# A change to a kernel

A Trainium2 kernel in raw Bass. Each change is traced through the code before it is run; then its result is given, and at the end why.

## The inputs

From the reference program:

~~~python
D_MODEL = 1024
BATCH = 1
SEQ = 256
DEPTH = 1
HEAD_DIM = 64
DILATED_GROUPS = ((128, 1), (512, 4), (2048, 16))
N_DIL = len(DILATED_GROUPS)
HEADS_PER_GROUP = 8
N_ATTN_HEADS = N_DIL * HEADS_PER_GROUP
ATTN_WIDTH = N_ATTN_HEADS * HEAD_DIM
ATTN_OUT_WIDTH = HEADS_PER_GROUP * HEAD_DIM
ATTN_BLOCK = 128
N_REL_BUCKETS = 32
REL_MAX_DISTANCE = 2048
D_INNER = 2 * D_MODEL
SSM_HEAD_DIM = 64
N_SSM_HEADS = D_INNER // SSM_HEAD_DIM
N_SSM_GROUPS = 4
HEADS_PER_SSM_GROUP = N_SSM_HEADS // N_SSM_GROUPS
D_STATE = 128
CONV_WIDTH = 4
SSD_CHUNK = 128
XBC_WIDTH = D_INNER + 2 * N_SSM_GROUPS * D_STATE
N_BRANCHES = 2
D_FF = -(-8 * D_MODEL // (3 * 256)) * 256
IN_PROJ_WIDTH = 3 * ATTN_WIDTH + D_INNER + XBC_WIDTH + N_SSM_HEADS + N_BRANCHES * D_MODEL
EPS = 1e-6
DEPTH_2 = 4
GRID_W = 64
CTX_LEN = 256
N_MIXERS = 3
D_FF_2 = 4 * D_MODEL
GLA_HEADS = 4
GLA_KEY_DIM = D_MODEL // 2
GLA_VAL_DIM = D_MODEL
GLA_DK = GLA_KEY_DIM // GLA_HEADS
GLA_DV = GLA_VAL_DIM // GLA_HEADS
def setup_inputs(seed=0):
    out = dict(first_inputs(seed))
    for name, value in second_inputs(seed + 1).items():
        if name != "x":
            out[name + "_2"] = value
    return out
def setup_inputs(seed=0):
    import zlib
    import numpy as np
    out = dict(_drawn_inputs(seed))
    spreads = {}
    factors = {'norm1_w': 2.782,
     'conv_b': 3.427,
     'ssm_norm_w': 4.72,
     'norm2_w': 3.795,
     'g_norm_mix_2': 5.091,
     'g_norm_mlp_2': 3.401,
     'gla_b_g_2': 4.261,
     'gla_g_head_2': 8.0,
     'conv_b_pw1_2': 43.289,
     'conv_b_dw_2': 37.326,
     'conv_ln_g_2': 43.538,
     'conv_ln_b_2': 178.795,
     'conv_b_pw2_2': 64.0,
     'attn_g_q_2': 28.379,
     'attn_g_k_2': 25.991,
     'd_skip': 2.9}
    for name, (base, spread) in spreads.items():
        noise = np.random.default_rng([zlib.crc32(name.encode()), seed]).standard_normal(out[name].shape)
        drawn = base * np.exp(spread * noise) if base else spread * noise
        out[name] = __import__('jax').numpy.asarray(drawn.astype(out[name].dtype))
    for name, factor in factors.items():
        out[name] = (out[name] * factor).astype(out[name].dtype)
    return out
~~~

## The kernel

This version passes the check below. Parts that the changes do not touch are left out, as marked.

~~~python
from contextlib import ExitStack
import numpy as np
import concourse.bass as bass
from concourse import mybir
F32 = mybir.dt.float32
F32R = mybir.dt.float32r
ALU = mybir.AluOpType
ACT = mybir.ActivationFunctionType
AX = mybir.AxisListType
P = 128
D = 1024
KC = D // P
S = 256
T2 = 2 * S
# ... lines 15 to 17 left out
RAW = 4
SPL = 2
MODU = 24
# ... lines 21 to 25 left out
TOGETHER = 6
COND = 2 * (TOGETHER - 1)
HD = 64
# ... lines 29 to 45 left out
GH = 4
# ... lines 47 to 53 left out
def layout(items):
    at, n = {}, 0
    for name, w in items:
        at[name] = (n, w)
        n += w
    return at, n
VEC, NVEC = layout([
# ... lines 61 to 115 left out
class Role:
    def __init__(self, eng, sems):
        self.eng, self.sems, self.n = eng, sems, {}
    def value(self, key):
        return self.n.get(key, 0)
    def next(self, name, k=1, key=None):
        key = key or "w " + name
        self.n[key] = self.n.get(key, 0) + k
        return self.sems[name], self.value(key)
    def made(self, name, k=1):
        self.n["m " + name] = self.n.get("m " + name, 0) + k
        return self.sems[name], k
    def answered(self, made, taken):
        return self.sems[taken], self.value("m " + made)
    def own(self, name):
        return self.sems[name], self.value("m " + name)
SEMS = (["raw_loaded%d" % i for i in range(RAW)] + [
    "first_loaded", "params_loaded", "tables_loaded", "x_loaded", "ctx_loaded", "first_summed", "rel_table", "rel_stored", "rel_loaded0", "rel_loaded1", "wg2_loaded",
# ... lines 134 to 139 stand in the diff
    "y_gated", "gates_used", "dt_abs", "dt_log", "dta_ready", "sums_ready", "xs_turned", "xs_taken", "b_turned", "b_taken",
    "toend_in", "toend_exp", "toend_ready", "state_ready", "state_taken", "cb_ready", "cb_taken",
    "spread_ready", "gap_ready", "decay_ready", "spread_exp", "mix_ready", "y_ready", "y_taken",
    "zg_ready", "z_ready", "zlog_ready", "cum_ready", "expb_ready", "gaps_ready", "kd_exp", "kd_ready",
    "kdt_ready", "kdt_taken", "att_ready", "att_taken", "s_ready", "s_taken", "o_ready", "o_taken", "osq_ready",
# ... lines 145 to 147 left out
def unit_plan():
# ... lines 149 to 164 left out
    for i in range(LAYERS):
        if i % 3 == 0:
            run(("gla_g1", i // 3), 1)
# ... lines 168 to 171 left out
        elif i % 3 == 1:
            run("pw1", 8)
            run("pw2", 4)
        else:
            run("att_k", 2)
# ... lines 177 to 218 left out
def together(m):
    first = MODU // TOGETHER
# ... lines 221 to 230 left out
def places(ring):
    split = [p for p, (what, k) in enumerate(ring) if not is_mod(what)]
    plain = [p for p, (what, k) in enumerate(ring) if is_mod(what)]
    at = {}
# ... lines 235 to 247 left out
    b.raw = [sb(ctx, f"raw{i}", [P, KC, UC]) for i in range(RAW)]
    b.whi = [sb(ctx, f"whi{i}", [P, KC, UC], F32R) for i in range(SPL)]
    b.wlo = [sb(ctx, f"wlo{i}", [P, KC, UC], F32R) for i in range(SPL)]
    b.x = sb(ctx, "x", [P, KC, T2])
    b.part = [sb(ctx, f"part{i}", [P, T2]) for i in range(4)]
    b.rstd = sb(ctx, "rstd", [P, T2])
# ... lines 254 to 258 left out
    b.small = sb(ctx, "small", [P, 64])
# ... lines 260 to 266 left out
            b.bias = [sb(st, "bias", [P, 2 * NG, S])[:], b.x[:, 0:2 * NG, S:T2]]
# ... lines 268 to 291 left out
    b.xn = [sb(ctx, f"xn{n}", [P, KC, T2], F32R) for n in ("hi", "lo")]
# ... lines 293 to 321 left out
    b.bank = [ctx.enter_context(nc.psum_tensor(f"bank{i}", [P, 512], F32)) for i in range(8)]
# ... lines 323 to 328 left out
def inverses_of(b, j, first, tiles):
    o = first + 2 * tiles * (j % 2)
    return b.small[:, o:o + 2 * tiles].rearrange("p (q o) -> p q o", o=2)
# ... lines 332 to 351 left out
    return S if i == LAYERS - 1 else T2
def decay_buffers(b, h, d):
    if (h, d) == (0, 1):
        return [b.silu[:, KC - 1 - n, :] for n in range(5)]
    return [a[:] for a in b.part] + [b.rstd[:]]
# ... lines 357 to 362 stand in the diff
PAIR_STEPS = [(j, qt) for j in range(QH // 2) for qt in (0, 2, 1, 3)]
SCORE_BANKS, TURNED_BANKS, VALUE_BANKS = ((0, 1), (6, 7)), (4, 5), (2, 3)
def turns_by(n):
    return 3 * ((n + 1) // 2) + 2 * ((n + 1) % 2)
def turned_exps(b, n, odd):
# ... lines 368 to 370 left out
def sums_of(b, j):
    o = 48 * (j % 2)
    return b.small[:, o:o + 8].rearrange("p (q o) -> p q o", o=2)
def loads(nc, b, dram, R, sp):
    o, w = CST["ones"]
# ... lines 376 to 380 left out
    split, plain, at = places(ring)
    vector = vector_plan()
    for pos in range(len(ring)):
        if pos >= RAW:
            before = pos - RAW
            if is_mod(ring[before][0]):
                sp.wait_ge(R.sems["mod_rows"], plain.index(before) + 1)
            else:
                sp.wait_ge(R.sems["lo_ready"], split.index(before) + 1)
        sp.dma_start(b.raw[pos % RAW][:].rearrange("p k n -> p (k n)"), wall[pos]) \
            .then_inc(R.sems[f"raw_loaded{pos % RAW}"], 16)
        for block in loaded_behind(*ring[pos]):
            n = vector.index(block)
            if block[1] == 0:
                sp.wait_ge(R.sems["chunk_taken"], 2 * at[("mlp_in", block[0][1] - 1), 0] + 2)
# ... lines 396 to 399 left out
        if pos == 1:
# ... lines 401 to 412 left out
def products(nc, b, R, pe, ring):
    mm = nc.tensor.matmul
    g = {"chunks": 0, "unit": 0, "norms": 0, "mods": 0}
    split, plain, at = places(ring)
    bank = b.bank
    cst = lambda name: b.cst[:, CST[name][0]:CST[name][0] + CST[name][1]]
    ident, ones, tri = cst("ident"), cst("ones"), cst("tri")
    def three(out, w, x, first, last):
        (wh, wl), (xh, xl) = w, x
        mm(out, wh, xh, start=first, stop=False)
        mm(out, wh, xl, start=False, stop=False)
        return mm(out, wl, xh, start=False, stop=last)
    def unit(x, t, kc=KC, k0=0, tokens_out=False, fresh=False, single=False,
# ... lines 426 to 428 left out
        for c in range(1 if single else 2):
# ... lines 430 to 446 left out
            last.then_inc(*R.made("chunk_ready", both))
# ... lines 448 to 451 left out
    def first_units(x, tokens, kc=KC, tail=4, single=False):
        columns = [(n, c) for n in range(2) for c in range(1 if single and not n else 2)]
        made = lambda n: 2 if single and not n else 1
        first = g["unit"]
# ... lines 456 to 466 left out
        for m, (n, c) in enumerate(columns):
# ... lines 468 to 471 left out
            last.then_inc(*R.made("chunk_ready", made(n)))
# ... lines 473 to 475 left out
    def slow_unit(x, t):
        s = g["unit"] % SPL
        pe.wait_ge(*R.next("lo_ready"))
        for c in range(2):
            R.next("chunk_taken")
            pe.wait_ge(R.sems["chunk_taken"], g["chunks"] - 1)
            for k in range(KC):
                last = three(bank[2 + c][:, 0:t], [w[s][:, k, c * P:(c + 1) * P] for w in (b.whi, b.wlo)],
                             [h[:, k, 0:t] for h in x], k == 0, k == KC - 1)
                if k == KC - 1:
                    last.then_inc(*R.made("chunk_ready"))
# ... lines 487 to 490 left out
    def mods(layer, n, bank_of_sums, first):
        for _ in range(n):
            m = g["mods"]
            pos = plain[m]
# ... lines 495 to 504 left out
            pe.wait_ge(R.sems[f"raw_loaded{pos % RAW}"], 16 * (pos // RAW + 1))
# ... lines 506 to 520 left out
    def group_sums(n):
# ... lines 522 to 525 left out
        for j in range(VGROUP):
            last = mm(bank[6][32 * j:32 * j + 32, :], one, b.modacc[:, done % 2, j, :, :].rearrange("p a n -> p (a n)"),
                      start=(n == 0), stop=(n == VGROUPS - 1))
        last.then_inc(*R.made("group_summed"))
    def group_turn():
# ... lines 531 to 533 left out
        for q in range(VW // P):
            last = mm(out[:, :, q, :], b.heads[:, q * P:(q + 1) * P], cst("heads"), start=True, stop=True)
        last.then_inc(*R.made("group_ready"))
    def stage(n, x, t, fresh=False, beside=None, between=None, ahead=0, **kw):
        for k in range(n):
            what, number = ring[split[g["unit"] - max(ahead - k, 0)]]
            if k >= ahead:
                unit(x, t, fresh=fresh and k == 0, between=between and (lambda: between(k)), **kw)
# ... lines 542 to 554 left out
    def column_sums(t):
        pe.wait_ge(*R.next("stat_read"))
        g["norms"] += 1
        for c in range(KC):
            pe.wait_ge(*R.next("square_ready"))
            mm(bank[4][:, 0:t], ones, b.part[c % 4][:, 0:t], start=(c == 0), stop=(c == KC - 1)) \
                .then_inc(*R.made("first_summed" if c < KC - 1 else "sum_ready"))
    def keep_on(n, out):
        for _ in range(n):
            mm(out[:, :], ones, cst("restart"), start=True, stop=True)
    def norm_sum(t, n=KC, within=None):
        if g["norms"]:
# ... lines 567 to 577 stand in the diff
        mm(bank[4][:, 0:S], ones, b.part[c % 4][:, 0:S], start=(c == 0), stop=(c == KC - 1)) \
            .then_inc(*R.made("first_summed" if c < KC - 1 else "sum_ready"))
    g["norms"] += 1
    stage(6, b.xn1, S, fresh=True)
    pe.wait_ge(R.sems["params_loaded"], 48)
    pe.wait_ge(R.sems["tables_loaded"], 32)
    pe.wait_ge(R.sems["stat_read"], 1)
    for gr in range(NG):
        last = mm(bank[(4, 6, 7)[gr]][0:GROUP_HEADS, 0:384], b.relb[:, gr * GROUP_HEADS:(gr + 1) * GROUP_HEADS],
# ... lines 587 to 589 left out
    stage(6, b.xn1, S, tokens_out=True)
    pe.wait_ge(R.sems["chunk_taken"], 2 * at["z"])
    pe.wait_ge(R.sems["mod_taken"], 1)
    def beside(before):
        for k in range(8):
            s = g["unit"] % SPL
            pe.wait_ge(*R.next("lo_ready"))
            for c in range(2):
                if k:
                    pe.wait_ge(R.sems["fill_taken"], before + 2 * k + c - 1)
                for r in range(KC):
                    last = three(bank[2 + c][:, 0:S], [w[s][:, r, c * P:(c + 1) * P] for w in (b.whi, b.wlo)],
                                 [h[:, r, 0:S] for h in b.xn1], r == 0, r == KC - 1)
                    if r == KC - 1:
                        last.then_inc(*R.made("chunk_ready"))
# ... lines 605 to 608 left out
            g["unit"] += 1
# ... lines 610 to 627 left out
    def values(n):
        j, qt = PAIRS[n]
        pe.wait_ge(R.sems["turned_taken"], sum(len(turned_groups(q)) for _, q in PAIRS[:n + 1]))
        if qt == 0 and j:
            pe.wait_ge(R.sems["part_ready"], KC + j)
# ... lines 633 to 679 left out
    stage(4, b.ao, S, kc=4, fresh=True)
    stage(12, b.xn1, S)
    stage(1, b.xn1, S, tokens_out=True)
    pe.wait_ge(R.sems["chunk_taken"], 2 * at["gates"])
# ... lines 684 to 717 left out
    def group_sum(gr):
        pe.wait_ge(*R.next("square_ready", 2))
        pe.wait_ge(*R.next("stat_read"))
# ... lines 721 to 724 left out
        last.then_inc(*R.made("sum_ready"))
# ... lines 726 to 766 left out
    stage(1, b.big, S, fresh=True)
    group_sum(3)
    stage(3, b.big, S)
    stage(4, b.big, S, k0=KC, fresh=True)
    stage(4, b.big, S, fresh=True)
# ... lines 772 to 774 left out
        stage(n, b.xn1, S, fresh=(p == 0))
        stage(4, b.big, S, kc=n, fresh=True)
# ... lines 777 to 811 left out
        behind_norm(i, 0, T2, (T2, asked(i)), single=True)
        pe.wait_ge(R.sems["wg2_loaded"], 16 * (i // 3 + 1))
        pe.wait_ge(R.sems["chunk_taken"], 2 * at[("gla_qk", i // 3)])
        stage(2, b.xn, asked(i), beside=first_gates, ahead=1)
        stage(2, b.xn, T2)
        stage(4, b.xn, T2, tokens_out=True, beside=first_weights)
# ... lines 818 to 909 left out
        stage(8, b.xn, T2, between=join_before, beside=depthwise_before, ahead=2)
# ... lines 911 to 929 left out
    def attention():
# ... lines 931 to 993 left out
        stage(2, b.xn, T2, beside=heads_before, ahead=2)
        stage(1, b.xn, T2, tokens_out=True, beside=lambda k: heads_before(2))
        stage(4, b.xn, T2, beside=lambda k: heads_before(3 + k))
        pe.wait_ge(R.sems["chunk_taken"], 2 * at["att_out"])
# ... lines 998 to 1016 left out
        stage(4, b.xn, T2, fresh=True)
# ... lines 1018 to 1051 left out
def splits_and_functions(nc, b, R, act, ring):
    fn = nc.scalar.activation
    g = {"unit": 0, "taken": 0, "part": 0}
    blocks, plain, at = places(ring)
    bank = b.bank
    def tables():
        nc.scalar.preload_act_table_set("natural_log_exp_and_others")
    def split():
        u = g["unit"]
        pos = blocks[u]
        act.wait_ge(R.sems[f"raw_loaded{pos % RAW}"], 16 * (pos // RAW + 1))
        if u >= SPL:
            act.wait_ge(*R.next("chunk_ready", 2, "hl_free"))
        nc.scalar.copy(b.whi[u % SPL][:], b.raw[pos % RAW][:]).then_inc(*R.made("hi_ready"))
        g["unit"] += 1
    def part(dst, src=None, width=None, by_chunk=None):
        if by_chunk is None:
            act.wait_ge(*R.next("part_ready"))
        else:
            act.wait_ge(R.sems["chunk_taken"], by_chunk)
        src = b.part[g["part"] % 4][:, 0:width] if src is None else src
        nc.scalar.copy(dst, src).then_inc(*R.made("part_hi"))
        g["part"] += 1
    def chunk():
        act.wait_ge(*R.next("chunk_ready", 1, "evac"))
    def room():
        act.wait_ge(R.sems["chunk_taken"], R.value("evac") + (-2))
    def stage(n, body=None, last=False, ahead=False, skip=-1, made=0):
        for k in range(n):
            if not (last and k == n - 1) and not (ahead and k == (1 if n > 1 else -1)) and k != skip and k >= made:
                split()
            if body is None:
                R.n["evac"] = R.n.get("evac", 0) + 2
            else:
                body(k)
            g["taken"] += 1
    def bank_of(c):
        return bank[2 * (g["taken"] % SPL) + c]
# ... lines 1090 to 1096 stand in the diff
                R.n["evac"] += 1
                act.wait_ge(R.sems["chunk_taken"], R.value("evac"))
                square(2 * k + c, b.x[:, 2 * k + c, 0:t], t)
# ... lines 1100 to 1108 stand in the diff
            .then_inc(*R.made("stat_read"))
        act.wait_ge(*R.own("stat_read"))
        fn(b.rstd[:, 0:t], b.rstd[:, 0:t], ACT.Exp, scale=-0.5).then_inc(*R.made("rstd_ready"))
    tables()
    act.wait_ge(R.sems["dve_step"], 1)
    act.wait_ge(R.sems["x_loaded"], 16)
    for c in range(KC):
        if c >= 4:
            act.wait_ge(*R.next("first_summed"))
        fn(b.part[c % 4][:, 0:S], b.x[:, c, 0:S], ACT.Square).then_inc(*R.made("square_ready"))
    R.next("first_summed", 3)
    rstd_of(S, D)
    split()
    for c in range(KC):
        part(b.xn1[0][:, c, :], width=S)
    act.wait_ge(R.sems["params_loaded"], 48)
    cv = VEC["c"][0]
    fn(b.small[:, 0:16], b.vec[:, cv:cv + 16], ACT.Sigmoid).then_inc(*R.made("gate_ready"))
    stage(18)
    def z_column(c):
        chunk()
        nc.scalar.copy(b.z[:, 2 * (g["taken"] - at["z"]) + c, :], bank[2 + c][:, 0:S]).then_inc(*R.made("fill_taken"))
    def copy_normaliser():
        act.wait_ge(*R.next("norm_ready"))
        nc.scalar.copy(b.sg[0][:, 0:S], bank[5][:, S:T2]).then_inc(*R.made("norm_copied"))
    tables()
    for n, (j, qt) in enumerate(PAIRS):
        nk = P * (qt + 1)
        split()
        act.wait_ge(*R.next("neg_max"))
        for odd in range(2):
            col = 2 * (n % 2) + odd
            L = b.logits[n % 2][:, odd, :, 0:nk]
            fn(L, L, ACT.Exp, bias=b.small[:, 20 + col:21 + col],
               accum_out=b.small[:, 24 + col:25 + col]) \
# ... lines 1144 to 1154 left out
    def conv_in(k):
# ... lines 1156 to 1162 left out
        for c in range(2):
            n, w, bias = 2 * (k % 2) + c, VEC["conv_w"][0] + 4 * (2 * k + c) + 3, VEC["conv_b"][0] + 2 * k + c
# ... lines 1165 to 1181 left out
    fn(b.dt[:, 7, 0, :], b.vec[:, al:al + SSM_HEADS], ACT.Exp).then_inc(*R.made("act_step"))
    ab = b.dt[:, 1, :, :]
    fn(ab, ab, ACT.Exp, scale=-1.0).then_inc(*R.made("act_step"))
    act.wait_ge(*R.own("act_step"))
    fn(ab, ab, ACT.Ln, bias=1.0).then_inc(*R.made("dt_log"))
    def gate_column(j):
        chunk()
        nc.scalar.copy(gates_of(b, j // 2)[:, j % 2, :], bank[2 + j % 2][:, 0:S]).then_inc(*R.made("fill_taken"))
        if j % 2 and j < 15:
            split()
    def decays_of(n):
# ... lines 1193 to 1196 left out
        for h in range(4):
            head = quad * 4 + h
            last = fn(b.gap[n % 2][:, h, :], bank[5 + n % 2][:, h * P:(h + 1) * P], ACT.Relu, scale=-1.0,
                      bias=b.dt[:, 4, ct, head:head + 1])
# ... lines 1201 to 1204 left out
        fn(b.gap[n % 2][:], b.gap[n % 2][:], ACT.Exp, scale=-1.0).then_inc(*R.made("decay_ready"))
    def group_squares(gr):
        act.wait_ge(R.sems["y_gated"], 10 + 2 * gr)
        for c in range(2):
            fn(b.part[2 + c][:].rearrange("p (a t) -> p a t", t=S), b.xs[:, 4 * gr + 2 * c:4 * gr + 2 * c + 2, :],
               ACT.Square).then_inc(*R.made("square_ready"))
    def group_rstd(gr):
        r = b.rstd[:, (gr % 2) * S:(gr % 2 + 1) * S]
        act.wait_ge(*R.next("sum_ready"))
        fn(r, bank[7][:, 0:S], ACT.Ln, bias=b.small[:, 63:64], scale=4.0 / DI).then_inc(*R.made("stat_read"))
        act.wait_ge(*R.own("stat_read"))
        fn(r, r, ACT.Exp, scale=-0.5).then_inc(*R.made("rstd_ready"))
    def group_halves(gr):
        act.wait_ge(*R.next("part_ready", 4))
        nc.scalar.copy(b.big[0][:, 4 * gr:4 * gr + 4, :], b.xs[:, 4 * gr:4 * gr + 4, :]).then_inc(*R.made("part_hi", 4))
# ... lines 1220 to 1223 left out
    fn(b.dt[:, 6, 0, :], b.dt[:, 6, 0, :], ACT.Exp).then_inc(*R.made("toend_exp"))
# ... lines 1225 to 1240 left out
    split()
# ... lines 1242 to 1244 left out
    split()
# ... lines 1246 to 1248 left out
    def branches(k):
        R.n["evac"] += 2
        for c in range(2):
# ... lines 1252 to 1254 left out
            else:
                part(b.big[0][:, 2 * (k - 4) + c, :], width=S)
    stage(8, branches, made=2)
    stage(4, taken_squares(S))
    tables()
    rstd(S, D, ahead=False)
    for c in range(KC):
        part(b.xn1[0][:, c, :], width=S)
    for n in (8, 8, 6):
        def ffn(k):
# ... lines 1265 to 1267 left out
            R.n["evac"] += 1
            part(b.big[0][:, k, :], width=S, by_chunk=R.value("evac"))
        stage(n, ffn)
        stage(4, taken_squares(S) if n == 6 else None)
    tables()
# ... lines 1273 to 1286 stand in the diff
            for c in range(2):
                chunk()
                room()
                fn(b.sg[c][:, 0:t], bank_of(c)[:, 0:t], ACT.Sigmoid).then_inc(*R.made("gate_ready"))
        return body
    def gla(i, t):
        last_layer = i == LAYERS - 1
        def log_gate(h, d):
            z, ab, eb, enb, cum = decay_buffers(b, h, d)
            act.wait_ge(*R.next("z_ready"))
            fn(ab, z, ACT.Abs).then_inc(*R.made("act_step"))
            act.wait_ge(*R.own("act_step"))
            fn(ab, ab, ACT.Exp, scale=-1.0).then_inc(*R.made("act_step"))
            act.wait_ge(*R.own("act_step"))
            fn(ab, ab, ACT.Ln, bias=1.0).then_inc(*R.made("zlog_ready"))
        def decays(h, d):
            z, ab, eb, enb, cum = decay_buffers(b, h, d)
            act.wait_ge(*R.next("cum_ready"))
            fn(eb, cum, ACT.Exp, scale=1.0 / 16).then_inc(*R.made("expb_ready"))
            fn(enb[:, 0:asked(i)], cum[:, 0:asked(i)], ACT.Exp, scale=-1.0 / 16).then_inc(*R.made("expb_ready"))
            act.wait_ge(*R.next("gaps_ready"))
            fn(z, z, ACT.Exp, scale=1.0 / 16).then_inc(*R.made("kd_exp"))
        def turned(h, d):
            act.wait_ge(*R.next("kdt_ready"))
            nc.scalar.copy(turned_keys(b, h, d), bank[5][:].rearrange("p (a t) -> p a t", t=P)) \
                .then_inc(*R.made("kdt_taken"))
        def output_norm(h, half):
            act.wait_ge(*R.next("o_ready"))
            at = 4 * h + 2 * half
            for tt in range(2):
                fn(b.modrow[:], bank[6 + half][:, tt * DV:(tt + 1) * DV], ACT.Square,
                   accum_out=b.small[:, at + tt:at + tt + 1]).then_inc(*R.made("act_step"))
                act.wait_ge(*R.own("act_step"))
            fn(b.small[:, 16 + at:18 + at], b.small[:, at:at + 2], ACT.Ln, bias=b.small[:, 63:64], scale=1.0 / DV) \
                .then_inc(*R.made("act_step"))
            act.wait_ge(*R.own("act_step"))
            fn(b.small[:, 32 + at:34 + at], b.small[:, 16 + at:18 + at], ACT.Exp, scale=-0.5) \
# ... lines 1324 to 1327 left out
        def gated_parts(c, n, waits):
            for fc in range(c, c + n):
                act.wait_ge(*R.next("ot_taken", waits if fc == c else 1))
                nc.scalar.copy(b.xn[0][:, fc, 0:t], b.silu[:, fc, 0:t]).then_inc(*R.made("part_hi"))
# ... lines 1332 to 1342 left out
        stage(1, ahead=True)
# ... lines 1344 to 1375 left out
        stage(4, taken_squares(t), ahead=True)
    def conv():
        def glu(k):
# ... lines 1379 to 1384 left out
            fn(b.sg[0][:], bank_of(1)[:], ACT.Sigmoid, bias=b.vec[:, bg:bg + 1]).then_inc(*R.made("gate_ready"))
            if k:
                strips(k - 1)
        def strips(k):
            act.wait_ge(*R.next("strips_ready"))
            for r in range(4):
                nc.scalar.copy(b.strip[r][:], bank[4 + r][:]).then_inc(*R.made("strips_taken"))
# ... lines 1392 to 1395 left out
        stage(8, glu, ahead=True)
# ... lines 1397 to 1401 left out
        fn(b.nmean[:], bank[5][:], ACT.Copy, scale=1.0 / D).then_inc(*R.made("mean_taken"))
        act.wait_ge(R.sems["part_lo"], R.value("m part_hi"))
        for c in range(KC):
# ... lines 1405 to 1407 left out
            fn(b.part[c % 4][:], b.dw[:, c, :], ACT.Square).then_inc(*R.made("square_ready"))
        R.next("first_summed", 3)
        rstd_of(T2, D)
        for c in range(KC):
            act.wait_ge(*R.next("ln_ready"))
            if c >= 4:
                act.wait_ge(R.sems["part_lo"], R.value("m part_hi") + (-3))
            src = b.part[g["part"] % 4]
            fn(src[:], b.dw[:, c, :], ACT.Silu, bias=b.vec[:, VEC["ln_b"][0] + c:VEC["ln_b"][0] + c + 1]) \
                .then_inc(*R.made("act_step"))
            act.wait_ge(*R.own("act_step"))
            nc.scalar.copy(b.xn[0][:, c, :], src[:]).then_inc(*R.made("part_hi"))
            g["part"] += 1
        stage(4, taken_squares(T2), ahead=True)
        tables()
    def attention():
        def head_rstd(u):
            for n, c in enumerate(HEADS_OF_BLOCK[u]):
# ... lines 1426 to 1431 left out
                fn(b.sg[n][:], b.sg[n][:], ACT.Exp, scale=-0.5).then_inc(*R.made("rstd_ready"))
        def head_squares(u):
            if u:
                head_rstd(u - 1)
            for n, c in enumerate(HEADS_OF_BLOCK[u]):
                R.n["evac"] += 1
                act.wait_ge(R.sems["chunk_taken"], R.value("evac"))
                fn(b.part[n][:], b.aqk[:, c, :], ACT.Square).then_inc(*R.made("head_squares"))
            if not HEADS_OF_BLOCK[u]:
                R.n["evac"] += 2
        def exponent(n):
# ... lines 1443 to 1447 left out
            for odd in range(2):
                col = 2 * (n % 2) + odd
                fn(b.prob[n % 2][odd][:, 0:nk], bank[SCORE_BANKS[n % 2][odd]][:, 0:nk], ACT.Exp,
                   bias=b.small[:, 20 + col:21 + col], scale=HD ** -0.5,
                   accum_out=sums_of(b, j)[:, qt, odd:odd + 1]).then_inc(*R.made("exp_ready"))
        def copy_normaliser():
            act.wait_ge(*R.next("norm_ready"))
            nc.scalar.copy(normaliser_of(b), bank[TURNED_BANKS[1]][:]).then_inc(*R.made("norm_copied"))
        stage(2, head_squares, ahead=True)
# ... lines 1457 to 1469 left out
    for i in range(LAYERS):
        t = S if i == LAYERS - 1 else T2
        if i == 0:
            act.wait_ge(R.sems["ctx_loaded"], 16)
            act.wait_ge(R.sems["part_lo"], R.value("m part_hi"))
            for c in range(KC):
# ... lines 1476 to 1478 left out
                fn(b.part[c % 4][:], b.x[:, c, :], ACT.Square).then_inc(*R.made("square_ready"))
            R.next("first_summed", 3)
            split()
            rstd_of(T2, D)
        else:
            rstd(T2, D)
# ... lines 1485 to 1491 left out
        rstd(t, D, ahead=paired(i, 1))
        operand_parts(i, 1, t)
        def hidden(k):
# ... lines 1495 to 1498 left out
            for c in range(2):
                n = R.value("evac") + (c - 1)
                part(b.hid[0][:, 2 * k + c, 0:t], width=t, by_chunk=n)
        for p in range(4):
            stage(4, hidden, ahead=(p == 0 and paired(i, 1)))
            stage(4, taken_squares(T2) if p == 3 and i < LAYERS - 1 else None, last=(p == 3 and i == LAYERS - 1))
def halves_and_mixes(nc, b, R, pool, ring, dram):
    tt = nc.gpsimd.tensor_tensor
    g = {"part": 0}
    split, plain, at = places(ring)
    def part(hi, lo, src=None, width=None):
        pool.wait_ge(*R.next("part_hi"))
        src = b.part[g["part"] % 4][:, 0:width] if src is None else src
        tt(lo, src, hi, ALU.subtract).then_inc(*R.made("part_lo"))
        g["part"] += 1
    def sum_squares(t, n=KC):
        total = b.part[2][:, 0:t]
        for c in range(1, n - 1):
            pool.wait_ge(*R.next("square_ready", 2 if c == 1 else 1))
            if c > 1:
                pool.wait_ge(*R.own("square_summed"))
# ... lines 1520 to 1525 stand in the diff
    def parts(n, pair, t):
        for c in range(n):
            part(pair[0][:, c, 0:t], pair[1][:, c, 0:t], width=t)
    R.next("square_ready", KC)
    parts(KC, b.xn1, S)
# ... lines 1531 to 1534 left out
    for j in range(GROUP_HEADS // 2):
# ... lines 1536 to 1538 left out
        pool.dma_start(b.bias[j % 2], window).then_inc(R.sems[f"rel_loaded{j % 2}"], 16)
        if j == 3:
            part(b.ao[0][:, 0, 0:S], b.ao[1][:, 0, 0:S], width=S)
    for c in range(1, 4):
        part(b.ao[0][:, c, 0:S], b.ao[1][:, c, 0:S], width=S)
    R.next("square_ready", 2 * SSM_G)
# ... lines 1545 to 1548 left out
    for n in (8, 8, 6):
        parts(n, b.big, S)
    sum_squares(S)
    for i in range(LAYERS):
        t = S if i == LAYERS - 1 else T2
        if i == 0:
# ... lines 1555 to 1560 stand in the diff
            pool.dma_start(b.wg2[:], dram["wg2"][i // 3]).then_inc(R.sems["wg2_loaded"], 16)
            for c in range(KC):
                part(b.xn[0][:, c, 0:t], b.xn[1][:, c, 0:t], src=b.silu[:, c, 0:t])
        elif i % 3 == 1:
            pool.wait_ge(R.sems["part_lo"], g["part"])
            for k in range(KC):
# ... lines 1567 to 1575 left out
                    tt(b.nmean[:], b.dw[:, k, :], b.dw[:, 0, :] if k == 1 else b.nmean[:], ALU.add) \
                        .then_inc(*R.made("mean_summed"))
            R.next("square_ready", KC)
            parts_elsewhere(KC)
        else:
            pool.wait_ge(R.sems["chunk_taken"], 2 * at["att_k"] + 2)
# ... lines 1582 to 1587 stand in the diff
def vectors(nc, b, R, dve, ring):
    ttn, sct, stt, cp = nc.vector.tensor_tensor, nc.vector.tensor_scalar, nc.vector.scalar_tensor_tensor, \
        nc.vector.tensor_copy
    g = {"unit": 0, "taken": 0, "part": 0, "rows": 0}
    blocks, plain, at = places(ring)
    bank = b.bank
# ... lines 1594 to 1604 left out
    def step(ins):
        ins.then_inc(*R.made("dve_step"))
        dve.wait_ge(*R.own("dve_step"))
    def split():
        u = g["unit"]
        dve.wait_ge(*R.next("hi_ready"))
        ttn(b.wlo[u % SPL][:], b.raw[blocks[u] % RAW][:], b.whi[u % SPL][:], ALU.subtract).then_inc(*R.made("lo_ready"))
        g["unit"] += 1
    def part(width):
        if g["part"] >= 4:
            dve.wait_ge(*R.next("part_lo"))
        g["part"] += 1
        return b.part[(g["part"] - 1) % 4][:, 0:width]
# ... lines 1618 to 1620 left out
    def chunk():
        dve.wait_ge(*R.next("chunk_ready"))
    def bank_of(c):
        return bank[2 * (g["taken"] % SPL) + c]
# ... lines 1625 to 1649 left out
    def put_mods(layer, k, n, sums):
# ... lines 1651 to 1654 left out
        if k + n == MODU:
            dve.wait_ge(*R.own("mod_taken"))
            for which, name in enumerate(("g_mix", "g_mlp")):
                sc = m[:, (1 + 3 * which) * KC:(2 + 3 * which) * KC, :]
                stt(b.modg[layer % 2][:].rearrange("p (n c s) -> p n c s", n=2, s=2)[:, which, :, :], sc, 1.0,
                    vec(name, layer * KC, KC).unsqueeze(2).to_broadcast([P, KC, 2]), ALU.add, ALU.mult) \
                    .then_inc(*R.made("dve_step"))
            dve.wait_ge(*R.own("dve_step"))
    def multiply(layer, m):
        m -= VFIRST
        for op in range(8 * VMOD * m // VSPAN, 8 * VMOD * (m + 1) // VSPAN) if 0 <= m < VSPAN else ():
# ... lines 1666 to 1675 left out
            if kc:
                dve.wait_ge(R.sems["dve_step"], R.value("m dve_step") - 1)
# ... lines 1678 to 1681 left out
            ins.then_inc(*R.made("mod_multiplied" if op % 8 == 7 else "dve_step"))
# ... lines 1683 to 1688 left out
    def take_to(buf, t, off=0, reverse=False, scale=None):
        def body(k):
            for c in range(2):
                chunk()
                dst, src = at_chunk(buf, k * 2 + (off + c)), bank_of(c)[:, 0:t]
                if reverse:
                    dst = dst.rearrange("p (a t) -> p a t", t=P)
                    src = src.rearrange("p (a t) -> p a t", t=P)[:, :, ::-1]
                if scale is None:
                    cp(dst, src).then_inc(*R.made("chunk_taken"))
                else:
                    sct(dst, src, scale, None, ALU.mult).then_inc(*R.made("chunk_taken"))
        return body
    def norm1(name, dst=None):
        dve.wait_ge(*R.next("rstd_ready"))
        for c in range(KC):
            if name == "norm1" and c == 4:
                split()
            if dst is None:
                stt(part(S), b.x[:, c, 0:S], vec(name, c), b.rstd[:, 0:S], ALU.mult, ALU.mult) \
                    .then_inc(*R.made("part_ready"))
# ... lines 1710 to 1719 left out
    ttn(b.cond[:, :, COND:COND + 2], vec("c", 0, 16).rearrange("p (k s) -> p k s", s=2),
        b.small[:, 0:16].rearrange("p (k s) -> p k s", s=2), ALU.mult).then_inc(*R.made("cond_ready"))
    stage(6, take_to(b.qk, S, reverse=True))
# ... lines 1723 to 1727 left out
    stage(6, take_to(b.qk, S, off=12))
# ... lines 1729 to 1734 left out
    def front(n):
        j, qt = PAIRS[n]
        nk, o, col = P * (qt + 1), P - P * qt, 2 * (n % 2)
        L, bias = b.logits[n % 2], b.bias[j % 2].rearrange("p (o g) k -> p o g k", o=2)
# ... lines 1739 to 1741 left out
        for odd in range(2):
            stt(L[:, odd, 0:2, 0:nk], bank[4 + 2 * odd][:].rearrange("p (g k) -> p g k", g=2)[:, :, 0:nk], HD ** -0.5,
                bias[:, odd, 0:2, o:o + nk], ALU.mult, ALU.add).then_inc(*R.made("dve_step"))
        stt(L[:, :, 2, 0:nk], bank[7][:].rearrange("p (o k) -> p o k", o=2)[:, :, 0:nk], HD ** -0.5,
            bias[:, :, 2, o:o + nk], ALU.mult, ALU.add).then_inc(*R.made("logits_taken"))
        dve.wait_ge(*R.own("dve_step"))
# ... lines 1748 to 1799 left out
                    dve.wait_ge(R.sems["dve_step"], R.value("m dve_step") + (c - 1))
# ... lines 1801 to 1805 left out
    def conv_out(k):
# ... lines 1807 to 1810 left out
        if k < 8:
            dve.wait_ge(*R.next("z_sig"))
            z = b.z[:, 2 * k:2 * k + 2, :]
            ttn(z, z, b.part[k % 4][:].rearrange("p (a t) -> p a t", t=S), ALU.mult).then_inc(*R.made("z_gated"))
# ... lines 1815 to 1847 left out
    ttn(b.dt[:, 6, 0, :], b.dt[:, 5, 0, :], b.dt[:, 4, 0, :], ALU.subtract).then_inc(*R.made("toend_in"))
# ... lines 1849 to 1873 left out
    def take_y(n):
# ... lines 1875 to 1883 left out
        ttn(y, y, b.z[:, 2 * quad:2 * quad + 2, ct * P:(ct + 1) * P], ALU.mult).then_inc(*R.made("y_gated"))
    def group_norm(gr):
        dve.wait_ge(*R.next("rstd_ready"))
        dve.wait_ge(*R.own("y_gated"))
        for c in range(4 * gr, 4 * gr + 4):
            stt(b.xs[:, c, :], b.xs[:, c, :], vec("ssm_norm", c), b.rstd[:, (gr % 2) * S:(gr % 2 + 1) * S],
                ALU.mult, ALU.mult).then_inc(*R.made("part_ready"))
    def group_halves(gr):
        dve.wait_ge(R.sems["part_hi"], hi_before + 4 * gr + 4)
        cols = slice(4 * gr, 4 * gr + 4)
        ttn(b.big[1][:, cols, :], b.xs[:, cols, :], b.big[0][:, cols, :], ALU.subtract).then_inc(*R.made("part_lo", 4))
# ... lines 1895 to 1916 left out
    cp(b.small[:, 62:63], b.small[:, 63:64]).then_inc(*R.made("chunk_taken", 16))
# ... lines 1918 to 1921 left out
    def take_ssm(k):
        for c in range(2):
# ... lines 1924 to 1928 left out
            else:
                ttn(o, bank_of(c)[:, 0:S], o, ALU.add).then_inc(*R.made("chunk_taken"))
                dve.wait_ge(*R.own("chunk_taken"))
                step(ttn(o, o, gates_of(b, 4 + ch // 2)[:, ch % 2, :], ALU.mult))
                ttn(part(S), o, b.attn_out[:, ch, :], ALU.add).then_inc(*R.made("part_ready"))
        if k < 4:
            dve.wait_ge(R.sems["gate_ready"], gates_before + k + 1)
            o = b.attn_out[:, 2 * k:2 * k + 2, :]
            ttn(o, o, gates_of(b, k), ALU.mult).then_inc(*R.made("gates_used"))
# ... lines 1938 to 1941 left out
    gates_before = R.value("w gate_ready")
    stage(8, take_ssm, made=2)
    def add_to_x(k):
        for c in range(2):
            chunk()
            o = b.x[:, 2 * k + c, 0:S]
            ttn(o, bank_of(c)[:, 0:S], o, ALU.add).then_inc(*R.made("chunk_taken"))
    stage(4, add_to_x)
    norm1("norm2")
    for n in (8, 8, 6):
        def ffn(k):
            chunk()
            dve.wait_ge(*R.next("gate_ready"))
            ttn(b.sg[1][:, 0:S], bank_of(0)[:, 0:S], b.sg[0][:, 0:S], ALU.mult).then_inc(*R.made("chunk_taken"))
# ... lines 1956 to 1958 left out
            ttn(p, bank_of(1)[:, 0:S], b.sg[1][:, 0:S], ALU.mult).then_inc(*R.made("chunk_taken"))
# ... lines 1960 to 1963 left out
    def streams(t):
        return [(s, s * S) for s in range(t // S)]
    def mcol(i, v, c, s):
        o = 2 * (v * KC + c) + s
        return b.mod[i % 2][:, o:o + 1]
# ... lines 1969 to 1982 stand in the diff
            if c >= 3 if pairs else c:
                second_half(c - 2 if pairs else c - 1)
        if pairs:
            second_half(KC - 2)
        second_half(KC - 1)
        if ahead:
            take_rows(bank[5])
            take_mods(i + 1, which * GAPM, GAPM, bank[5])
# ... lines 1991 to 2002 left out
    def gla(i, t):
        last_layer = i == LAYERS - 1
        gi = i // 3
        def g1take(k):
            dve.wait_ge(*R.next("chunk_ready", 2))
# ... lines 2008 to 2012 left out
        def sum_gates(h, d):
            z, ab, eb, enb, cum = decay_buffers(b, h, d)
            dve.wait_ge(*R.next("zlog_ready"))
            step(stt(z, z, 0.0, ab, ALU.min, ALU.subtract))
# ... lines 2017 to 2021 left out
            ttn(z.rearrange("p (n t) -> p n t", t=GCH), c3[:, :, END[d]:END[d] + 1].to_broadcast([P, 8, GCH]),
                c3, ALU.subtract).then_inc(*R.made("gaps_ready"))
        def decay(h, d):
# ... lines 2025 to 2028 left out
            ttn(gated_queries(b, h, d)[:, 0:t], q[:, 0:t], eb[:, 0:t], ALU.mult).then_inc(*R.made("dve_step"))
            cp(b.ends[h % 2][d][:].unsqueeze(2),
               eb.rearrange("p (n t) -> p n t", t=GCH)[:, :, END[d]:END[d] + 1]).then_inc(*R.made("dve_step"))
            dve.wait_ge(*R.next("expb_ready"))
            ttn(kb[:, 0:t], k[:, 0:t], kb[:, 0:t], ALU.mult).then_inc(*R.made("dve_step"))
            dve.wait_ge(*R.next("kd_exp"))
            ttn(kd, k, z, ALU.mult).then_inc(*R.made("kd_ready"))
# ... lines 2036 to 2059 left out
        def gate_output(h, c, o, n, turn_bank):
# ... lines 2061 to 2063 left out
            ttn(r, turn_bank[:, o:o + n], r, ALU.mult).then_inc(*R.made("ot_taken"))
            if o == 0:
                in_place()
        def take_gate(k, c):
# ... lines 2068 to 2070 left out
            ttn(r, bank[2 + c][:, 0:t], r, ALU.mult).then_inc(*R.made("chunk_taken"))
        END = (GCH - 1, 0)
        def qk(k):
            for c in range(2):
                chunk()
                ch = 2 * k + c
                scale, t = ((D // 2 // GH) ** -0.5, asked(i)) if k < 2 else (1.0, T2)
                sct(b.gqk[:, ch, 0:t], bank_of(c)[:, 0:t], scale, None, ALU.mult).then_inc(*R.made("chunk_taken"))
# ... lines 2079 to 2093 left out
        stage(1, g1take, ahead=True)
# ... lines 2095 to 2149 left out
        stage(4, add_gated(i, 2, t), ahead=True)
    def conv(i):
# ... lines 2152 to 2181 left out
        stage(8, glu, ahead=True)
# ... lines 2183 to 2191 left out
            dve.wait_ge(R.sems["part_hi"], first + c + 1)
            ttn(b.xn[1][:, c, :], b.part[(first + c) % 4][:], b.xn[0][:, c, :], ALU.subtract).then_inc(*R.made("part_lo"))
            in_place()
        first = g["part"]
# ... lines 2196 to 2209 left out
        stage(4, take, ahead=True)
# ... lines 2211 to 2264 left out
        stage(2, take_heads, ahead=True)
# ... lines 2266 to 2312 left out
        sems = {n: ctx.enter_context(nc.semaphore(n)) for n in SEMS}
# ... lines 2314 to 2329 left out
def lay_out(a):
# ... lines 2331 to 2350 left out
    def unit(w):
# ... lines 2352 to 2453 left out
~~~

## The check

Each version is built for the chip and then run in the instruction-level simulator with its race detector on. The run must end, and the outputs must be finite and agree with the reference within bounds. A version can fail by a data race, a semaphore race, a deadlock, NaN or inf, wrong values, a read of memory that it has not written, or a refusal by the build. The simulator fills memory that was never written with NaN and refuses most reads of bytes that still belong to an earlier tile.

## Change 1, to the kernel above

~~~diff
--- before.py
+++ after.py
@@ -134,6 +134,7 @@
     "rope_loaded", "result_ready", "stored",
     "cond_ready", "mod_ready", "mod_taken", "mod_rows", "mod_rows_taken", "vmod_loaded0", "vmod_loaded1", "mod_multiplied", "group_summed", "group_rows", "group_ready", "hi_ready", "lo_ready", "chunk_ready", "chunk_taken", "part_ready", "part_hi", "part_lo",
     "dve_step", "act_step", "norm_input", "square_ready", "square_summed", "sum_ready", "stat_read", "rstd_ready",
+    "half_squared", "half_summed", "half_root", "half_part", "half_hi",
     "gate_ready", "rel_rows", "cin_ready", "conv_ready", "xbc_ready",
     "scores_ready", "piece_ready", "fill_taken", "z_sig", "z_gated", "logits_taken", "neg_max", "exp_ready", "recip_ready", "probs_ready", "turned_ready",
     "turned_taken", "values_ready",
@@ -357,6 +358,12 @@
 def join_bank(k):
     return 4 if k < KC - 2 else k - (KC - 2)
 OUT_ROWS = (1, 3)
+def halved(i, which):
+    return paired(i, which) and (i, which) != (0, 0)
+def second_unit(at, i, which):
+    if which:
+        return at[("mlp_in", i), 0] + 1
+    return at[("gla_g1", i // 3) if i % 3 == 0 else ("pw1", "att_k")[i - 1]] + 1
 def paired(i, which):
     return i < LAYERS - 1 or which == 0
 HEADS_OF_BLOCK = ((8, 9), (10, 11), (), (0, 1), (2, 3), (4, 5), (6, 7))
@@ -567,11 +574,18 @@
             pe.wait_ge(*R.next("stat_read"))
         g["norms"] += 1
         pe.wait_ge(*R.next("square_summed", n - 2))
-        mm(bank[4][:, 0:t], ones, b.part[2][:, 0:t], start=True, stop=False)
+        o = t - S
+        if o:
+            mm(bank[6][:, 0:o], ones, b.part[2][:, 0:o], start=True, stop=False)
+        mm(bank[4][:, o:t], ones, b.part[2][:, o:t], start=True, stop=False)
         if within:
             within()
+        if o:
+            pe.wait_ge(*R.next("half_squared"))
+            mm(bank[6][:, 0:o], ones, b.part[(n - 1) % 2][:, 0:o], start=False, stop=True) \
+                .then_inc(*R.made("half_summed"))
         pe.wait_ge(*R.next("square_ready", n))
-        mm(bank[4][:, 0:t], ones, b.part[(n - 1) % 2][:, 0:t], start=False, stop=True).then_inc(*R.made("sum_ready"))
+        mm(bank[4][:, o:t], ones, b.part[(n - 1) % 2][:, o:t], start=False, stop=True).then_inc(*R.made("sum_ready"))
     pe.wait_ge(R.sems["first_loaded"], 32)
     for c in range(KC):
         pe.wait_ge(*R.next("square_ready"))
@@ -1090,7 +1104,10 @@
     def square(c, src, t):
         if c == 2 or c >= 4:
             act.wait_ge(*R.next("square_summed"))
-        fn(b.part[c % 2][:, 0:t], src, ACT.Square).then_inc(*R.made("square_ready"))
+        o = t - S if c == KC - 1 else 0
+        if o:
+            fn(b.part[c % 2][:, 0:o], src[:, 0:o], ACT.Square).then_inc(*R.made("half_squared"))
+        fn(b.part[c % 2][:, o:t], src[:, o:t], ACT.Square).then_inc(*R.made("square_ready"))
     def taken_squares(t):
         def body(k):
             for c in range(2):
@@ -1100,9 +1117,25 @@
         return body
     def rstd(t, width, ahead=True):
         R.next("square_summed")
-        if ahead:
-            split()
-        rstd_of(t, width)
+        if t == T2:
+            R.next("chunk_ready", 2, "hl_free")
+            g["unit"] += 1
+            rstd_by_halves(width)
+        else:
+            if ahead:
+                split()
+            rstd_of(t, width)
+    def rstd_by_halves(width):
+        act.wait_ge(*R.next("half_summed"))
+        fn(b.rstd[:, 0:S], bank[6][:, 0:S], ACT.Ln, bias=b.small[:, 63:64], scale=1.0 / width) \
+            .then_inc(*R.made("act_step"))
+        act.wait_ge(*R.next("sum_ready"))
+        fn(b.rstd[:, S:T2], bank[4][:, S:T2], ACT.Ln, bias=b.small[:, 63:64], scale=1.0 / width) \
+            .then_inc(*R.made("stat_read"))
+        act.wait_ge(*R.own("act_step"))
+        fn(b.rstd[:, 0:S], b.rstd[:, 0:S], ACT.Exp, scale=-0.5).then_inc(*R.made("half_root"))
+        act.wait_ge(*R.own("stat_read"))
+        fn(b.rstd[:, S:T2], b.rstd[:, S:T2], ACT.Exp, scale=-0.5).then_inc(*R.made("rstd_ready"))
     def rstd_of(t, width):
         act.wait_ge(*R.next("sum_ready"))
         fn(b.rstd[:, 0:t], bank[4][:, 0:t], ACT.Ln, bias=b.small[:, 63:64], scale=1.0 / width) \
@@ -1273,14 +1306,22 @@
     rstd(S, D, ahead=False)
     def operand_parts(i, which, t):
         for c in range(KC):
-            act.wait_ge(*R.next("part_ready"))
+            by_halves = c == 0 and halved(i, which)
+            if not by_halves:
+                act.wait_ge(*R.next("part_ready"))
             p = b.part[g["part"] % 4]
             for s in range(t // S):
+                if by_halves:
+                    act.wait_ge(*R.next("part_ready" if s else "half_part"))
                 o, sc, sh = s * S, 2 * (which * KC + c) + s, 2 * (3 * which * KC + c) + s
                 fn(p[:, o:o + S], p[:, o:o + S], ACT.Identity, scale=b.modg[i % 2][:, sc:sc + 1],
                    bias=b.mod[i % 2][:, sh:sh + 1]).then_inc(*R.made("act_step"))
+            if by_halves:
+                act.wait_ge(R.sems["act_step"], R.value("m act_step") - 1)
+                nc.scalar.copy(b.xn[0][:, c, 0:S], p[:, 0:S]).then_inc(*R.made("half_hi"))
+            o = S if by_halves else 0
             act.wait_ge(*R.own("act_step"))
-            nc.scalar.copy(b.xn[0][:, c, 0:t], p[:, 0:t]).then_inc(*R.made("part_hi"))
+            nc.scalar.copy(b.xn[0][:, c, o:t], p[:, o:t]).then_inc(*R.made("part_hi"))
             g["part"] += 1
     def wide_gates(t):
         def body(k):
@@ -1520,6 +1561,11 @@
             tt(total, b.part[c % 2][:, 0:t], b.part[0][:, 0:t] if c == 1 else total, ALU.add) \
                 .then_inc(*R.made("square_summed"))
         R.next("square_ready")
+    def copy_ahead(u):
+        pos = split[u]
+        pool.wait_ge(R.sems[f"raw_loaded{pos % RAW}"], 16 * (pos // RAW + 1))
+        pool.wait_ge(R.sems["chunk_ready"], 2 * (u + 1 - SPL))
+        nc.gpsimd.tensor_copy(b.whi[u % SPL][:], b.raw[pos % RAW][:]).then_inc(R.sems["hi_ready"], 1)
     def parts_elsewhere(n):
         R.next("part_hi", n)
         g["part"] += n
@@ -1555,6 +1601,7 @@
             R.next("square_ready", KC)
         else:
             sum_squares(T2)
+            copy_ahead(second_unit(at, i, 0))
         parts_elsewhere(KC)
         if i % 3 == 0:
             pool.wait_ge(R.sems["chunk_taken"], 2 * at[("gla_g1", i // 3)])
@@ -1582,6 +1629,8 @@
             pool.dma_start(b.rope[:], dram["rope"]).then_inc(R.sems["rope_loaded"], 16)
             parts(KC, b.xn, T2)
         sum_squares(t)
+        if halved(i, 1):
+            copy_ahead(second_unit(at, i, 1))
         parts_elsewhere(KC)
         for p in range(4):
             parts(KC, b.hid, t)
@@ -1969,14 +2018,25 @@
     def norm_mod(i, which, t):
         ahead = i < LAYERS - 1
         pairs = paired(i, which)
-        dve.wait_ge(*R.next("rstd_ready"))
         def second_half(c):
+            o = S if c == 0 and halved(i, which) else 0
+            if o:
+                dve.wait_ge(*R.next("half_hi"))
+                ttn(b.xn[1][:, c, 0:o], b.part[(first + c) % 4][:, 0:o], b.xn[0][:, c, 0:o], ALU.subtract) \
+                    .then_inc(*R.made("dve_step"))
             dve.wait_ge(R.sems["part_hi"], first + c + 1)
-            ttn(b.xn[1][:, c, 0:t], b.part[(first + c) % 4][:, 0:t], b.xn[0][:, c, 0:t], ALU.subtract) \
+            ttn(b.xn[1][:, c, o:t], b.part[(first + c) % 4][:, o:t], b.xn[0][:, c, o:t], ALU.subtract) \
                 .then_inc(*R.made("part_lo"))
         first = g["part"]
         for c in range(KC):
-            ttn(part(t), b.x[:, c, 0:t], b.rstd[:, 0:t], ALU.mult).then_inc(*R.made("part_ready"))
+            o = S if c == 0 and halved(i, which) else 0
+            column = part(t)
+            if o:
+                dve.wait_ge(*R.next("half_root"))
+                ttn(column[:, 0:o], b.x[:, c, 0:o], b.rstd[:, 0:o], ALU.mult).then_inc(*R.made("half_part"))
+            if c == 0:
+                dve.wait_ge(*R.next("rstd_ready"))
+            ttn(column[:, o:t], b.x[:, c, o:t], b.rstd[:, o:t], ALU.mult).then_inc(*R.made("part_ready"))
             if pairs and c == 2:
                 second_half(0)
                 split()
~~~

### Trace

1. Hunks in order.
- SEMS: five new names.
- `halved`, `second_unit`: `halved` holds for (1,0), (2,0), (3,0), (0,1), (1,1), (2,1).
- `norm_sum`: at t=512, columns 0:256 go to bank 6 and 256:512 stay in bank 4; adds `half_squared`, `half_summed`.
- `square`: chunk 7 in two instructions.
- `rstd`: at T2 no Act split, but `hl_free` and `g["unit"]` still advance; new `rstd_by_halves`.
- `operand_parts`: chunk 0 by halves, with `half_part`, `half_hi`.
- Pool `copy_ahead`: writes `whi[u % SPL]`, increments `hi_ready`; called twice.
- `norm_mod`: chunk 0 by halves, `rstd_ready` wait moved.

2. Do the Act skips match the Pool copies? Act skips when t == T2 in `rstd`: i=1,2,3 for the first norm (i=0 takes the branch with its own `split()` and `rstd_of`), and i=0,1,2 for the second. Pool calls `copy_ahead(second_unit(at, i, 0))` in the `else` of `if i == 0`, and the other under `if halved(i, 1)`. The sets are equal. For i=3, second norm, t=S: `ahead=paired(3,1)` is False, so no split on either side. `("pw1", "att_k")[i - 1]` is indexed only with i=1,2.

3. Is the unit number right? Act runs one unit ahead, so when a norm starts, unit A (the stage's first) is already split and the removed split was A+1. `second_unit` gives A+1. `stage(..., ahead=True)` then splits A+2 at k=0 and skips k=1. For gla, A is the single `gla_g1` unit and A+1 the first `gla_qk` unit. The numbers agree; the construction of `at` is left out.

4. Waits of the removed split: `raw_loaded` and `chunk_ready`. For u=A+1 Act would have waited for 2·(u+1−SPL)=2A; `copy_ahead` waits for 2·(u+1−2)=2A. This shows PE finished unit A−1, the last user of `whi[u % 2]`. The raw slot is refilled only after `lo_ready`, which DVE raises after reading `hi_ready`, so the Pool read is covered. The operands are SBUF only, so Pool may touch them; Pool already writes F32R tiles through `tt(lo, ...)`.

5. `hi_ready` now has two incrementers. Could Pool's A+1 increment overtake Act's for A? Pool's copy follows `sum_squares`, whose c=6 addition needs the seventh `square_ready`. In `taken_squares`, chunk 6 is squared at k=3, after that trip's `split()` of A on Act, a strict FIFO queue by the Trainium skill. Act's increment is first.

6. Could Act's A+2 increment overtake Pool's A+1? Act waits for `hl_free` 2·(A+1), so PE must finish unit A, which contracts all eight chunks of xn. DVE runs `second_half(0)`, then `split()` at c == 2 (waiting for A+1), and only afterwards makes the lo parts of later chunks. Thus DVE passed its wait before A+2 can be counted. No wait on `hi_ready` has two candidate increments.

7. PSUM. First matmul on bank 6 has start=True, then bank 4; the pair closes separately, with `half_summed` and `sum_ready`. The groups are in different banks, so neither clears the other's bits. Is bank 6 free beforehand? In gla it holds outputs read by `output_norm` and `scale_output`; those feed xn, which the output product read earlier on PE. In attention, banks 6 and 7 hold scores whose exponentials feed the output. The conv strips are copied before the second pointwise product. The previous norm's `Ln` of bank 6 precedes `stat_read` on Act, and PE waits for that. `group_sums` also accumulates in bank 6; its loads wait for the first `mlp_in` unit to be taken, so it belongs to the MLP. Its call sites, and the bank given to `keep_on`, are left out.

8. Act reads bank 6 while PE may still write bank 4: different banks, no collision. It reads only `bank[4][:, S:T2]`, exactly what was written.

9. Squares: chunk 7 lies in `part[1]`. `half_squared` follows 0:256 and `square_ready` follows 256:512; PE waits for each before its own columns. `square_ready` still counts 8 per norm, and Pool reads only chunks 0..6. At t=S, o=0 and both sides reduce to the old form.

10. Rstd: Ln of 0:256 (`act_step`), Ln of 256:512 (`stat_read`), then each Exp after its own wait. DVE's early read of rstd 0:256 waits for `half_root`. The other Exp touches disjoint columns.

11. Can DVE's early `column[:, 0:o]` write hit a part slot still read? `half_root` implies `half_summed`, after PE's reads of all of `part[2]` and of `part[1][:, 0:256]`; Pool's reads ended at `square_summed`. The only pending read is `part[1][:, 256:512]`, and the upper columns are written after `rstd_ready`. Whatever the slot, no overlap.

12. `operand_parts`, c=0: wait `half_part`, Identity 0:256; wait `part_ready`, Identity 256:512. `m act_step` − 1 covers the first, then the copy raises `half_hi`; `own("act_step")` covers the second, then `part_hi`. For c=1 the old path runs. Cycle? DVE gives `half_part`, then waits for `rstd_ready`, which Act issued earlier; it reaches `half_hi` only after columns 0..2. `part()` for those needs only older `part_lo` counts. Nothing closes a loop.

13. `second_half(0)`: the lower half raises only `dve_step`; PE learns of it through `part_lo`, raised by the next DVE instruction. Is that enough? By the Trainium skill VectorE's queue is FIFO and the next operation starts after the pipe empties, and `front` relies on the same form with `logits_taken`. The additional `dve_step` counts are tracked in the same Role, so relative waits such as `m dve_step` − 1 stay right.

14. For (0,0) and the last second norm, o=0 and `rstd_ready` is waited for at c == 0 before the first product. Counts match `rstd_of`.

15. Weighing: no printed line yields a fault. The riskiest new access is Pool's write of `whi` with its shared `hi_ready`; `pool.wait_ge(R.sems["chunk_ready"], 2 * (u + 1 - SPL))` and the order in steps 5 and 6 close it. What remains open is hidden use of bank 6 around the norm. The forecast is a pass.

Verdict before the run: it passes the check (chance of passing: 77 in 100).

### Result

The version passed the check.

## Why change 1 passed

A near version failed with a data race:

~~~text
PsumBankConflict: PSUM bank conflict (core 0): Activation READ(bank4) and the earlier PE WRITE(bank4) both use PSUM bank 4, partitions 0-31, and nothing orders them: the earlier instruction is PE instruction #6504 and engine Activation is only synchronized with PE instructions through #6503.
Prior Instruction I-8088 :  PE Matmult wait:S[square_ready]>=48 out=[dt.float32@bank4_set+256:[[512, 128], [1, 256]]] in=[dt.float32@part1_set+256:[[512, 128], [1, 256]], dt.float32@cst_set+128:[[1240, 128], [1, 128]]] start_tensor_calc=False stop_tensor_calc=True tile_size=(128, 128) tile_position=(0, 0)  update:S[sum_ready]++1
[cut]
~~~

From that version to this one:

~~~diff
--- before.py
+++ after.py
@@ -575,12 +575,14 @@
         g["norms"] += 1
         pe.wait_ge(*R.next("square_summed", n - 2))
-        mm(bank[4][:, 0:t], ones, b.part[2][:, 0:t], start=True, stop=False)
+        o = t - S
+        if o:
+            mm(bank[6][:, 0:o], ones, b.part[2][:, 0:o], start=True, stop=False)
+        mm(bank[4][:, o:t], ones, b.part[2][:, o:t], start=True, stop=False)
         if within:
             within()
-        if t == T2:
+        if o:
             pe.wait_ge(*R.next("half_squared"))
-            mm(bank[4][:, 0:S], ones, b.part[(n - 1) % 2][:, 0:S], start=False, stop=False) \
+            mm(bank[6][:, 0:o], ones, b.part[(n - 1) % 2][:, 0:o], start=False, stop=True) \
                 .then_inc(*R.made("half_summed"))
-        o = t - S
         pe.wait_ge(*R.next("square_ready", n))
         mm(bank[4][:, o:t], ones, b.part[(n - 1) % 2][:, o:t], start=False, stop=True).then_inc(*R.made("sum_ready"))
@@ -1126,5 +1128,5 @@
     def rstd_by_halves(width):
         act.wait_ge(*R.next("half_summed"))
-        fn(b.rstd[:, 0:S], bank[4][:, 0:S], ACT.Ln, bias=b.small[:, 63:64], scale=1.0 / width) \
+        fn(b.rstd[:, 0:S], bank[6][:, 0:S], ACT.Ln, bias=b.small[:, 63:64], scale=1.0 / width) \
             .then_inc(*R.made("act_step"))
         act.wait_ge(*R.next("sum_ready"))
~~~

The place most easily broken is the early half of the norm. `rstd_by_halves` reads PSUM after `half_summed`, while PE may still run the last matmul into `bank[4][:, o:t]`.

In the near version the lower sum also lay in bank 4. Its Activation waited only for `half_summed` and then read `bank[4][:, 0:S]`. The message names PE #6504, the write at `bank4_set+256` that updates `sum_ready`, and says Activation is synchronized only through #6503, likely the matmul that raises `half_summed`. The reading instruction is cut off; it is likely the first `Ln`.

The columns are disjoint, but the rule is by bank and quadrant. The Trainium skill's PSUM page says TensorE writes and ScalarE reads of one bank and quadrant collide even at disjoint columns, with error 1004; the message applies the same rule.

In this version `mm(bank[6][:, 0:o], ...)` and `bank[6][:, 0:S]` in the `Ln` put the early read in another bank. The later read, `bank[4][:, S:T2]`, comes after `sum_ready`, raised by that norm's last write to bank 4. Each bank also has its own `start=True` matmul and its own closing matmul, so neither group clears the other's bits.

The trace in hindsight. The forecast was right. Step 8 decided it: Act reads bank 6 while PE may write bank 4, and the near run shows the collision when both are bank 4. Step 7 closed the accumulation bits.

Step 13 is false where it says "the next operation starts after the pipe empties". The Trainium skill's VectorE page says a next operation that is not held starts earlier, and that this gap is no data-visibility fence. The simulator accepted the order; the chip was not run.

The closing step put the greatest risk on Pool's `whi` write, not on the bank that the near version broke.

Steps 3 and 7 rested partly on left-out lines: the construction of `at`, the call sites of `group_sums` and the bank given to `keep_on`. The pass settles these doubts for the simulator.

To carry over. When a PSUM sum is split so that one half is read early, check that the half still being written lies in another bank (or quadrant): disjoint columns of one bank do not separate a TensorE write from a ScalarE read.
